# A change to a kernel

A Trainium2 kernel in raw Bass. Each change is traced through the code before it is run; then its result is given, and at the end why.

## The inputs

From the reference program:

~~~python
D_MODEL = 1024
BATCH = 1
SEQ = 256
DEPTH = 2
N_MIXERS = 2
N_A_LAYERS = (DEPTH + 1) // 2
N_B_LAYERS = DEPTH // 2
CHUNK = 128
GATE_WIDTH = D_MODEL
GATE_GROUPS = 8
GATE_GROUP_DIM = GATE_WIDTH // GATE_GROUPS
WINDOW_DILATIONS = ((128, 1), (512, 4), (2048, 16))
N_DIL_GROUPS = len(WINDOW_DILATIONS)
ATT_HEADS = 8
HEAD_DIM = 64
ATT_WIDTH = ATT_HEADS * HEAD_DIM
N_BUCKETS = 32
MAX_EXACT = N_BUCKETS // 2
REL_MAX_DISTANCE = max(w for w, _ in WINDOW_DILATIONS)
D_FF = 4 * D_MODEL
EPS = 1e-6
NEG_INF = -1e30
CHUNK_2 = 64
POOL_WINDOWS = (2, 4, 8, 16)
N_POOL_GROUPS = len(POOL_WINDOWS)
POOL_GROUP_DIM = D_MODEL // N_POOL_GROUPS
CONV_WIDTH = 3
D_FF_2 = ((8 * D_MODEL // 3 + 255) // 256) * 256
N_SUB = 3
N_MOD = 3
RMS_EPS = 1e-6
N_POOL_LAYERS = (DEPTH + 1) // 2
N_CONV_LAYERS = DEPTH // 2
_drawn_inputs = setup_inputs
def setup_inputs(seed=0):
    out = dict(first_inputs(seed))
    for name, value in second_inputs(seed + 1).items():
        if name != "x":
            out[name + "_2"] = value
    return out
def setup_inputs(seed=0):
    import zlib
    import numpy as np
    out = dict(_drawn_inputs(seed))
    spreads = {}
    factors = {'a_ln_b': 4.474}
    for name, (base, spread) in spreads.items():
        noise = np.random.default_rng([zlib.crc32(name.encode()), seed]).standard_normal(out[name].shape)
        drawn = base * np.exp(spread * noise) if base else spread * noise
        out[name] = __import__('jax').numpy.asarray(drawn.astype(out[name].dtype))
    for name, factor in factors.items():
        out[name] = (out[name] * factor).astype(out[name].dtype)
    return out
~~~

## The kernel

This version passes the check below. Parts that the changes do not touch are left out, as marked.

~~~python
from contextlib import ExitStack
import math
import numpy as np
import concourse.bass as bass
from concourse import mybir
ALU = mybir.AluOpType
ACT = mybir.ActivationFunctionType
AX_X = mybir.AxisListType.X
F32 = mybir.dt.float32
F32R = mybir.dt.float32r
P = 128
D = 1024
KT = D // P
TOKENS = 256
TT = TOKENS // P
SLAB = 2048
UPK = 4
UPN = SLAB // UPK
DOWNK = SLAB // D
RING = 5
LEAD = 3
FILL = 4
NORM_FILLS = TT * KT // FILL
# ... lines 24 to 27 left out
COLS = D // 2
# ... lines 29 to 45 left out
CONV_W = 3
ROWS = {}
for _name, _n in (("mix", 2 * KT), ("mlp", 2 * KT), ("norm", 6 * KT), ("convw", CONV_W * KT), ("bs", GROUPS), ("c", KT)):
    ROWS[_name] = (sum(n for _, n in ROWS.values()), _n)
N_ROWS = sum(n for _, n in ROWS.values())
# ... lines 51 to 84 left out
    both = np.concatenate([full[:, :P, :], full[:, P:, P:]], axis=2)
    return np.ascontiguousarray(both.transpose(1, 0, 2).astype(np.float32))
class Phase:
    def __init__(self, slab, up, tr, split, norm):
        self.slab, self.up, self.tr, self.split, self.norm = slab, up, tr, split, norm
def mid_fill(p, name, c):
    return p.tr + NORM_FILLS + TT * c + min(max(c - 1, 0), MOD_FILLS * len(MODS.get(name, ())))
# ... lines 92 to 96 left out
def plan():
    def fused(name, slabs, chunks):
        fills = NORM_FILLS + TT * chunks + MOD_FILLS * len(MODS.get(name, ()))
        return name, slabs * chunks, chunks, fills, TT * chunks, 1
    parts = [
        ("setup", 0, 0, 3, 0, 0),
        ("gate_in", 8, 4, NORM_FILLS, 0, 1),
        ("positions", 0, 0, GROUPS, 0, 0),
        ("gate_out", 4, 0, NORM_FILLS, NORM_FILLS, 0),
        fused("mlp0", 4, MLP_CHUNKS),
        ("qkv", 18, 9, NORM_FILLS + 6 * TT, 0, 1),
        ("attn", 0, 0, 6 * PAIRS, 0, 0),
        ("attn_out", 2, 0, 0, 0, 0),
        fused("mlp1", 4, MLP_CHUNKS),
        ("final1", 0, 0, 0, 0, 1),
        fused("ffn0", 3, FFN_CHUNKS),
# ... lines 113 to 120 stand in the diff
    at, c = {}, [0, 0, 0, 0, 0]
    for name, *n in parts:
        at[name] = Phase(*c)
        c = [a + b for a, b in zip(c, n)]
    at["end"] = Phase(*c)
    return at
def build(nc, x, mix_norm_g, mlp_norm_g, final_norm_g, a_w_in, a_ln_g, a_ln_b, a_w_s, a_b_s, a_w_out,
# ... lines 128 to 130 left out
    at = plan()
    N_SLABS = at["end"].slab
    ctx = ExitStack()
    with ctx:
        def sb(name, shape, dt=F32):
            return ctx.enter_context(nc.sbuf_tensor(name, shape, dt))
        def sem(name):
            return ctx.enter_context(nc.semaphore(name))
        raw_at = -(-nc.sbuf_base // 32) * 32
        raw = sb("raw", [P, RING, SLAB])
        w_lo = nc.alloc_sbuf_tensor_at("w_lo", [P, RING, SLAB], F32R, offset=raw_at)
        w_hi = sb("w_hi", [P, RING, SLAB], F32R)
        ada_raw = sb("ada_raw", [P, 2, SLAB])
        ada_acc = sb("ada_acc", [P, ADA_COLS])
        res = sb("res", [P, TT, D])
        xn = sb("xn", [P, TT, D])
        xT_at = -(-nc.sbuf_base // 32) * 32
# ... lines 148 to 155 stand in the diff
        ident = flip[:, 1, :]
        ones = sb("ones", [P, P])
        vecT = sb("vecT", [P, N_ROWS])
        adabT = sb("adabT", [P, 2, 72])
        cond = sb("cond", [P, KT])
        sumsq = sb("sumsq", [P, TT, 2])
        msq = sb("msq", [P, TT])
# ... lines 163 to 172 left out
        region = sb("region", [P, 9232])
        g_u = region[:, 0:2048].rearrange("p (t n) -> p t n", t=TT)
        g_v = region[:, 2048:4096].rearrange("p (t n) -> p t n", t=TT)
        ln_g = region[:, 4096:5120]
        ln_b = region[:, 5120:6144]
        ws_raw = region[:, 6144:7168].rearrange("p (g n) -> p g n", g=GROUPS)
        ws_T = region[:, 7168:8192].rearrange("p (g n) -> p g n", g=GROUPS)
        rows = region[0:N_ROWS, 8192:8320]
        rows_b = region[0:72, 8320:8576].rearrange("p (l n) -> p l n", l=2)
        tail = ADA_COLS - NG * VLEN
        rel = ada_acc[0:N_BUCKETS + 1, tail - NG * HEADS:tail]
        mask_sb = ada_acc[0:N_BUCKETS + 1, tail:ADA_COLS].rearrange("p (g n) -> p g n", g=NG)
        bias_v = ada_acc[0:HEADS, tail:ADA_COLS]
        bias_t = ada_acc[:, 5 * D:8 * D].rearrange("p (b e g n) -> p b e g n", b=2, e=2, g=NG)
        qkT = region[:, 0:6144].rearrange("p (f n) -> p f n", f=24)
        v_tok = region[:, 6144:9216].rearrange("p (t n) -> p t n", t=TT)
        gate_B = region[:, 0:3072].rearrange("p (s n) -> p s n", s=3)
        gF = region[:, 4096:5120]
# ... lines 191 to 197 stand in the diff
        acc = ctx.enter_context(nc.psum_tensor("acc", [P, TT, D], F32))
        tr_ps = ctx.enter_context(nc.psum_tensor("tr_ps", [P, 2, 512], F32))
        raw_landed = [sem(f"raw_landed{i}") for i in range(RING)]
        ada_landed = [sem(f"ada_landed{i}") for i in range(2)]
        x_landed, small_landed = sem("x_landed"), sem("small_landed")
        ln_landed, mask_landed = sem("ln_landed"), sem("mask_landed")
        bias_stored = sem("bias_stored")
        bias_landed = [sem(f"bias_landed{i}") for i in range(2)]
        row_landed, gF_landed, ps_landed = sem("row_landed"), sem("gF_landed"), sem("ps_landed")
        ws_landed = sem("ws_landed")
        out_stored = sem("out_stored")
        hi_ready, lo_ready, slab_used = sem("hi_ready"), sem("lo_ready"), sem("slab_used")
        ada_step = sem("ada_step")
        consts_ready, ws_masked = sem("consts_ready"), sem("ws_masked")
        up0_ready, acc_ready = sem("up0_ready"), sem("acc_ready")
        tr_ready, tr_hi, tr_read = sem("tr_ready"), sem("tr_hi"), sem("tr_read")
        y_half, xT_ready = sem("y_half"), sem("xT_ready")
        res_ready, sumsq_ready, rstd_ready = ([sem(f"{n}{t}") for t in range(TT)]
                                              for n in ("res_ready", "sumsq_ready", "rstd_ready"))
        xn_ready = sem("xn_ready")
        msq_ready = sem("msq_ready")
        gelu_done, relu_done, mlp_mid = sem("gelu_done"), sem("relu_done"), sem("mlp_mid")
        var_ready, ln_rstd, vn_ready, mix_ready, gated = (sem("var_ready"), sem("ln_rstd"), sem("vn_ready"),
                                                          sem("mix_ready"), sem("gated"))
        cond_ready = sem("cond_ready")
        bias_ps_ready, bias_sb_ready = sem("bias_ps_ready"), sem("bias_sb_ready")
        qkv_copied = sem("qkv_copied")
        score_ready, logit_ready, prob_ready = sem("score_ready"), sem("logit_ready"), sem("prob_ready")
        norm_ready, bank_shared = sem("norm_ready"), sem("bank_shared")
        pv_ready, o_hi, o_lo = sem("pv_ready"), sem("o_hi"), sem("o_lo")
        silu_done, ffn_mid = sem("silu_done"), sem("ffn_mid")
        mod_ready = sem("mod_ready")
        gate_ps_ready, gate_ready = sem("gate_ps_ready"), sem("gate_ready")
# ... lines 231 to 237 stand in the diff
                                        "conv_in", "ffn3", "final2")}
        XN = {n: i for i, n in enumerate(n for n in NORM if n != "final1")}
        XT = {n: i for i, n in enumerate(n for n in XN if n not in ("pool", "final2"))}
        SUBS = ["ffn0", "pool", "ffn1", "ffn2", "conv_in", "ffn3"]
        up_view = lambda r: r.rearrange("p (k n) -> p k n", k=UPK)
        down_view = lambda r: r.rearrange("p (k n) -> p k n", k=DOWNK)
        ffn_view = lambda r: r.rearrange("p (k h n) -> p k h n", k=UPK, h=2)
        def up_src(w, s, col):
            return w[s * 512:(s + 1) * 512, bass.ds(col, UPN)].rearrange("(k p) n -> p k n", p=P)
        def load_bias(eng, h):
            e, b = h % 2, h // 2 % 2
            for j, n, count in (((0, 0, NG),), ((0, 2, 1), (1, 0, 2)))[e]:
                skew = bass.AP(tensor=bias_rows.tensor, offset=(h * NG + n) * VLEN, ap=[[1, P], [VLEN, count], [1, TOKENS]])
                eng.dma_start(bias_t[:, b, e, j:j + count], skew).then_inc(bias_landed[b], 16)
        def item(i):
            p, r = divmod(i, 4)
            return p, r // 2, r % 2
        def logits_of(t, e):
            src = xn[:, e, 0:NG * TOKENS] if t else mid[:, :, :].rearrange("p t n -> p (t n)")[:, e * NG * P:(e + 1) * NG * P]
            return src.rearrange("p (g n) -> p g n", g=NG)
# ... lines 258 to 263 stand in the diff
            return acc[:, 1, (q - POOLS // 2) * 512:(q - POOLS // 2 + 1) * 512]
        def turned_of(p, e, k):
            flat = ada_raw[:, p % 2, :]
            if k == 0:
                return flat[:, e * NG * TOKENS:(e + 1) * NG * TOKENS].rearrange("p (g n) -> p g n", g=NG)
            if e == 0:
                return flat[:, 2 * NG * TOKENS:2 * NG * TOKENS + NG * P].rearrange("p (g n) -> p g n", g=NG)
            return pre[:, p % 2, 0:NG * P].rearrange("p (g n) -> p g n", g=NG)
        @block.sync
        def _(sp):
            sp.dma_start(res[:, :, :], x.rearrange("b (t p) n -> p (b t) n", p=P)).then_inc(x_landed, 16)
            srcs = {"mix": mix_norm_g.rearrange("l (k p) -> (l k) p", p=P),
                    "mlp": mlp_norm_g.rearrange("l (k p) -> (l k) p", p=P),
                    "norm": norm_g_2.rearrange("l s (k p) -> (l s k) p", p=P),
                    "convw": conv_w_2.rearrange("j w (k p) -> (j w k) p", p=P),
                    "bs": a_b_s[0],
                    "c": c_2.rearrange("b (k p) -> (b k) p", p=P)}
            for name, (r0, n) in ROWS.items():
# ... lines 282 to 284 left out
            def load(g, src, view):
                slot = g % RING
                if g >= RING:
                    sp.wait_ge(slab_used, g - RING + 1)
                dst = view(raw[:, slot, :])
                for h in range(2):
                    if len(src.shape) == 4:
                        part = (slice(None), slice(None), h)
# ... lines 293 to 295 left out
                    sp.dma_start(dst[part], src[part]).then_inc(raw_landed[slot], 16)
# ... lines 297 to 314 left out
            def mlp(name, layer):
                g = at[name].slab
                def up(g, j):
# ... lines 318 to 390 left out
        def _(pool):
# ... lines 392 to 407 left out
            def root_of(src, by, op, t, ready):
                nc.gpsimd.tensor_scalar(msq[:, t:t + 1], src, by, EPS, op, ALU.add).then_inc(msq_ready, 1)
# ... lines 410 to 426 left out
        def _(act):
            def split_hi(n):
                if n < N_SLABS:
                    slot = n % RING
                    act.wait_ge(raw_landed[slot], 32 * (n // RING + 1))
                    nc.scalar.activation(w_hi[:, slot, :], raw[:, slot, :], ACT.Copy).then_inc(hi_ready, 1)
            def ahead(g):
                split_hi(g + LEAD)
            def hi_part(dst, tr):
                act.wait_ge(tr_ready, tr + 1)
                src = tr_ps[:, tr % 2, 0:dst.shape[1] * P].rearrange("p (f n) -> p f n", n=P)
                nc.scalar.activation(dst, src, ACT.Copy).then_inc(tr_hi, 1)
            def squares(n, t):
                for c in range(2):
# ... lines 441 to 444 left out
                    cols = slice(c * COLS, (c + 1) * COLS)
                    nc.scalar.activation(xn[:, t, cols], res[:, t, cols], ACT.Square, scale=D ** -0.5,
                                         accum_out=sumsq[:, t, c:c + 1]).then_inc(sumsq_ready[t], 1)
            def norm_out(name, t, gain_of):
                for b in range(KT // FILL):
                    fill = at[name].tr + (KT // FILL) * t + b
                    act.wait_ge(tr_ready, fill + 1)
# ... lines 452 to 461 left out
                    a.then_inc(tr_read, 1)
            def enter(name, gain_of, before=(), after=(), sub=None):
                norms = [NORM[name]] if name != "ffn0" else [NORM["final1"], NORM["ffn0"]]
                for g in before:
                    ahead(g)
                for n in norms:
                    squares(n, 0)
                if sub is not None:
                    act.wait_ge(mod_ready, sub + 1)
                if gain_of is not None:
                    norm_out(name, 0, gain_of)
                for n in norms:
                    squares(n, 1)
                if gain_of is not None:
                    norm_out(name, 1, gain_of)
                for g in after:
                    ahead(g)
# ... lines 479 to 489 left out
            act.wait_ge(tr_read, 1)
            c0 = ROWS["c"][0]
            nc.scalar.activation(cond[:, :], vecT[:, c0:c0 + KT], ACT.Silu).then_inc(cond_ready, 1)
# ... lines 493 to 497 left out
            for c in range(4):
                ahead(g)
                dst = (g_v, g_u)[c // 2]
                for t in range(TT):
                    if t == 0:
                        act.wait_ge(up0_ready, c + 1)
                    else:
                        act.wait_ge(slab_used, g + 2)
# ... lines 506 to 515 left out
            def mlp(name):
# ... lines 517 to 519 left out
                def hidden(c, t, g):
                    if t == 0:
                        act.wait_ge(up0_ready, p.up + c + 1)
                    else:
                        act.wait_ge(slab_used, g + 2)
                    nc.scalar.activation(pre[:, t, :], up_ps[:, t, :], ACT.Relu).then_inc(relu_done, 1)
# ... lines 526 to 559 left out
            for c in range(6):
# ... lines 561 to 565 left out
                for t in range(TT):
                    if t == 0:
                        act.wait_ge(up0_ready, p.up + c + 1)
                    else:
                        act.wait_ge(slab_used, g + 2)
                    nc.scalar.activation(stage[c % 3][:, t, 0:UPN], up_ps[:, t, :], ACT.Copy).then_inc(qkv_copied, 1)
                ahead(g + 1)
            for b in range(3):
# ... lines 574 to 579 left out
                for t in range(TT):
                    if t == 0:
                        act.wait_ge(up0_ready, p.up + 6 + b + 1)
                    else:
                        act.wait_ge(slab_used, g + 2)
# ... lines 585 to 596 left out
            def copy_probs(i):
# ... lines 598 to 600 left out
                for k in range(t + 1):
                    tr = p.tr + attn_fill(i) + k
                    act.wait_ge(tr_ready, tr + 1)
# ... lines 604 to 606 left out
                    nc.scalar.activation(dst, tr_ps[:, tr % 2, 0:NG * P].rearrange("p (g n) -> p g n", g=NG), ACT.Copy)\
                        .then_inc(tr_read, 1)
            def out_hi(pair):
                act.wait_ge(pv_ready, pair + 1)
                nc.scalar.activation(hT_hi[:, pair, :], up_ps[:, 1, 0:TOKENS], ACT.Copy).then_inc(o_hi, 1)
# ... lines 612 to 629 left out
            def ffn(name):
                p = at[name]
                unit0 = ADA_AT.get(name)
                def gates(c, t, g):
                    if t == 0:
                        act.wait_ge(up0_ready, p.up + c + 1)
                    else:
                        act.wait_ge(slab_used, g + 2)
                    nc.scalar.activation(pre[:, t, 0:HALF], up_ps[:, t, 0:HALF], ACT.Silu).then_inc(silu_done, 1)
# ... lines 639 to 670 left out
            enter("ffn0", affine(0), [last("ffn0") - 1], [last("ffn0")], 0)
            ffn("ffn0")
            enter("pool", None)
            def scaled_means(q):
                act.wait_ge(means_ready, q + 1)
                for f in range(2):
                    k = 2 * q + f
                    a = nc.scalar.activation(pool_y[:, k, :], means_of(q)[:, f * TOKENS:(f + 1) * TOKENS],
                                             ACT.Copy, scale=gain[:, 1, k:k + 1])
                a.then_inc(means_scaled, 1)
            def means_hi(q):
                act.wait_ge(pool_moved, q + 1)
                k = slice(2 * q, 2 * q + 2)
                nc.scalar.activation(xT_hi[:, k, :], pool_y[:, k, :], ACT.Copy).then_inc(pool_hi, 1)
# ... lines 685 to 688 left out
                means_hi(q - 1)
            means_hi(POOLS - 1)
            ahead(last("pool"))
            enter("ffn1", affine(2), (), [last("ffn1")], 2)
            ffn("ffn1")
            enter("ffn2", affine(3), (), [last("ffn2")], 3)
            ffn("ffn2")
# ... lines 696 to 724 stand in the diff
            enter("final2", None)
        @block.vector
        def _(dve):
            steps = [0]
            def own(ins):
                ins.then_inc(dve_step, 1)
                steps[0] += 1
                dve.wait_ge(dve_step, steps[0])
            def split_lo(n):
                if n < N_SLABS:
                    slot = n % RING
                    dve.wait_ge(hi_ready, n + 1)
                    nc.vector.tensor_tensor(w_lo[:, slot, :], raw[:, slot, :], w_hi[:, slot, :].bitcast(F32),
                                            ALU.subtract).then_inc(lo_ready, 1)
            def ahead(g):
                split_lo(g + LEAD)
            def lo_part(hi, lo, tr, h):
                dve.wait_ge(tr_hi, h + 1)
                src = tr_ps[:, tr % 2, 0:lo.shape[1] * P].rearrange("p (f n) -> p f n", n=P)
                nc.vector.tensor_tensor(lo, src, hi.bitcast(F32), ALU.subtract).then_inc(tr_read, 1)
            def scale_tokens(n, t):
                dve.wait_ge(rstd_ready[t], n + 1)
                for c in range(2):
                    cols = slice(c * COLS, (c + 1) * COLS)
                    nc.vector.tensor_scalar(xn[:, t, cols], res[:, t, cols], rstd[:, t:t + 1], None, ALU.mult)\
                        .then_inc(xn_ready, 1)
            def norm_split(name, t, ks=range(0, KT, 2)):
                for k in ks:
                    fill = (KT // FILL) * t + k // FILL
                    if k % FILL == 0:
                        dve.wait_ge(y_half, NORM_FILLS * XT[name] + fill + 1)
                    else:
                        dve.wait_ge(tr_read, at[name].tr + fill + 1)
                    src = xn[:, t, k * P:(k + 2) * P].rearrange("p (k n) -> p k n", n=P)
                    hi, lo = xT_hi[:, k:k + 2, t * P:(t + 1) * P], xT_lo[:, k:k + 2, t * P:(t + 1) * P]
                    own(nc.vector.tensor_copy(hi, src))
                    nc.vector.tensor_tensor(lo, src, hi.bitcast(F32), ALU.subtract).then_inc(xT_ready, 1)
            def enter(name, products, before=(), after=(), last_norm=None):
                for c in range(2):
                    products(0, c)
                for g in before:
                    ahead(g)
                if last_norm is not None:
                    last_norm(0)
                    for c in range(2):
                        products(1, c)
                scale_tokens(NORM[name], 0)
                if last_norm is None:
                    products(1, 0)
                if name in XT:
                    norm_split(name, 0, (0, 2))
                if last_norm is None:
                    products(1, 1)
                else:
                    last_norm(1)
                if name in XT:
                    norm_split(name, 0, (4, 6))
                scale_tokens(NORM[name], 1)
                if name in XT:
                    norm_split(name, 1)
                for g in after:
                    ahead(g)
# ... lines 787 to 800 left out
            def mod_sums(name, c):
# ... lines 802 to 805 left out
                dve.wait_ge(tr_ready, fill + 1)
                nc.vector.tensor_reduce(mod_sum[:, q * FILL:(q + 1) * FILL],
                                        tr_ps[:, fill % 2, :].rearrange("p (f n) -> p f n", n=P),
                                        AX_X, ALU.add).then_inc(tr_read, 1)
# ... lines 810 to 812 left out
                dve.wait_ge(tr_read, fill + 1)
# ... lines 814 to 820 left out
            def residual(g, product, gate=None, sub=None):
                def products(t, c):
                    if sub is not None and (t, c) == (0, 0):
                        dve.wait_ge(gate_ready, sub + 1)
                    if (t, c) == (TT - 1, 1):
                        dve.wait_ge(slab_used, g + 1)
                    else:
                        dve.wait_ge(acc_ready, 3 * product + 2 * t + c + 1)
                    cols = slice(c * COLS, (c + 1) * COLS)
# ... lines 830 to 834 left out
                    nc.vector.tensor_tensor(res[:, t, cols], res[:, t, cols], src, ALU.add).then_inc(res_ready[t], 1)
                return products
            last = lambda name: at[name].slab - 1
            for n, dst in ((0, vecT[:, :]), (1, adabT[:, 0, :]), (2, adabT[:, 1, :])):
                dve.wait_ge(tr_ready, n + 1)
                nc.vector.tensor_copy(dst, tr_ps[:, n % 2, 0:dst.shape[1]]).then_inc(tr_read, 1)
            dve.wait_ge(tr_read, 3)
# ... lines 842 to 848 left out
            for c in range(4):
                ahead(g)
                if c == 1:
                    p = at["positions"]
                    for q in range(GROUPS):
                        dve.wait_ge(tr_ready, p.tr + q + 1)
                        nc.vector.tensor_copy(ws_T[:, q, :], tr_ps[:, (p.tr + q) % 2, 0:P]).then_inc(tr_read, 1)
# ... lines 856 to 869 left out
                if c == 2:
                    dve.wait_ge(ln_landed, 32)
                    for t in range(TT):
# ... lines 873 to 876 left out
                        nc.vector.tensor_tensor(g_v[:, t, :], g_v[:, t, :], ln_b, ALU.add).then_inc(vn_ready, 1)
# ... lines 878 to 880 left out
            for t in range(TT):
                dve.wait_ge(mix_ready, t + 1)
                for q in range(GROUPS):
                    cols = slice(q * P, (q + 1) * P)
# ... lines 885 to 926 left out
            for c in range(6):
                g = p.slab + 2 * c
                ahead(g)
                for n in ((), (c - 1,), (c - 1, c))[c % 3]:
                    for t in range(TT):
                        tr = tr0 + TT * n + t
                        dve.wait_ge(tr_ready, tr + 1)
                        nc.vector.tensor_copy(qkT[:, 4 * n:4 * n + 4, t * P:(t + 1) * P],
                                              tr_ps[:, tr % 2, :].rearrange("p (f n) -> p f n", n=P))\
                            .then_inc(tr_read, 1)
# ... lines 937 to 959 left out
            def normalise(i):
# ... lines 961 to 963 left out
                if i >= 4:
                    dve.wait_ge(tr_ready, at["attn"].tr + attn_fill(i - 4) + t + 1)
                src = logits_of(t, e)[:, :, 0:P * (t + 1)]
                nc.vector.tensor_scalar(probs_of(t, e).rearrange("p (g n) -> p g n", g=NG), src, rden[:, i:i + 1], None,
                                        ALU.mult).then_inc(norm_ready, 1)
# ... lines 969 to 985 left out
            def final(name, dst, t, ready):
                dve.wait_ge(rstd_ready[t], NORM[name] + 1)
                for c in range(2):
                    cols = slice(c * COLS, (c + 1) * COLS)
                    nc.vector.scalar_tensor_tensor(out=dst[:, t, cols], in0=res[:, t, cols], scalar=rstd[:, t:t + 1],
                                                   in1=gF[:, cols], op0=ALU.mult, op1=ALU.mult).then_inc(ready, 1)
# ... lines 992 to 1002 left out
            def ffn(name, sub):
# ... lines 1004 to 1007 left out
                def gated_mid(c, t):
                    dve.wait_ge(silu_done, 2 * (f0 + c) + t + 1)
                    nc.vector.tensor_tensor(mid[:, t, 0:HALF], pre[:, t, 0:HALF], up_ps[:, t, HALF:UPN],
                                            ALU.mult).then_inc(ffn_mid, 1)
# ... lines 1012 to 1052 left out
            enter("ffn0", residual(last("ffn0"), 3), [last("ffn0") - 1], [last("ffn0")], block_norm)
            ffn("ffn0", 0)
            enter("pool", residual(last("pool"), 4, 0.5, 0), ())
            dve.wait_ge(sums_ready, 1)
            def moved_means(q):
                dve.wait_ge(means_scaled, q + 1)
                for f in range(2):
                    n = 2 * q + f
                    y = pool_y[:, n, :]
                    a = nc.vector.scalar_tensor_tensor(out=y, in0=up_ps[:, q // 2, (q % 2) * TOKENS:(q % 2 + 1) * TOKENS],
                                                       scalar=mod[:, 1, n:n + 1], in1=y, op0=ALU.mult, op1=ALU.add)
                a.then_inc(pool_moved, 1)
            def means_lo(q):
                dve.wait_ge(pool_hi, q + 1)
                k = slice(2 * q, 2 * q + 2)
                nc.vector.tensor_tensor(xT_lo[:, k, :], pool_y[:, k, :], xT_hi[:, k, :].bitcast(F32), ALU.subtract)\
# ... lines 1069 to 1074 left out
            ahead(last("pool"))
            enter("ffn1", residual(last("ffn1"), 5, 1.0, 1), (), [last("ffn1")])
            ffn("ffn1", 2)
            enter("ffn2", residual(last("ffn2"), 6, 0.5, 2), (), [last("ffn2")])
            ffn("ffn2", 3)
            enter("conv_in", residual(last("conv_in"), 7, 0.5, 3), (), [last("conv_in")])
            p = at["conv_in"]
# ... lines 1082 to 1130 stand in the diff
            dve.wait_ge(gF_landed, 32)
            products = residual(last("final2"), 9, 0.5, 5)
            for t in range(TT):
                for c in range(2):
                    products(t, c)
            for t in range(TT):
                final("final2", xn, t, xn_ready)
        @block.tensor
        def _(pe):
            def mm(dst, a, b, start=False, stop=False):
                return nc.tensor.matmul(dst, a, b, start=start, stop=stop, skip_group_check=True)
            def up_tile(g, s, t, qs=range(UPK), x0=None):
                slot = g % RING
                a = slice(t * P, (t + 1) * P)
                for q in qs:
                    k = s * UPK + q
                    if x0 is not None and k % 2 == 0:
                        pe.wait_ge(xT_ready, x0 + KT // 2 * t + k // 2 + 1)
                    b = slice(q * UPN, (q + 1) * UPN)
                    mm(up_ps[:, t, :], xT_hi[:, k, a], w_hi[:, slot, b], start=(k == 0))
                    mm(up_ps[:, t, :], xT_hi[:, k, a], w_lo[:, slot, b])
                    last = mm(up_ps[:, t, :], xT_lo[:, k, a], w_hi[:, slot, b], stop=(k == KT - 1))
                return last
            def up_chunk(g, free=None, between=None):
                for s in range(2):
                    pe.wait_ge(lo_ready, g + s + 1)
                    for t in range(TT):
                        if s == 0 and free is not None:
                            pe.wait_ge(free[0], free[1] + t)
                        last = up_tile(g + s, s, t)
                        if (s, t) == (1, 0):
                            last.then_inc(up0_ready, 1)
                        if between is not None:
                            between(s, t)
                    last.then_inc(slab_used, 1)
            def down_tile(g, t, hi, lo, k0, start, cs=range(2), stop=False):
                slot = g % RING
# ... lines 1168 to 1184 left out
            def down_slab(g, hi, lo, k0, start, ready=None):
                pe.wait_ge(lo_ready, g + 1)
                for t in range(TT):
                    if ready is not None:
                        pe.wait_ge(tr_read, ready[0] + (t + 1) * ready[1])
                    last = down_tile(g, t, hi, lo, k0, start)
                last.then_inc(slab_used, 1)
            def down_last(g, hi, lo, k0, start, ready=None, between=None, pairs=False):
                for t in range(TT):
                    if ready is not None:
                        pe.wait_ge(tr_read, ready[0] + (t + 1) * ready[1])
                    if t == 0:
                        pe.wait_ge(lo_ready, g + 1)
                        if pairs:
                            pe.wait_ge(o_lo, PAIRS // 2)
                    last = down_tile(g, t, hi, lo, k0, start)
                    if t == 1:
                        last.then_inc(slab_used, 1)
                    else:
                        pe.wait_ge(lo_ready, g + 2)
                        if pairs:
                            pe.wait_ge(o_lo, PAIRS)
                    last = down_halves(g + 1, t, hi, lo, k0 + 2, between if t else None)
                last.then_inc(slab_used, 1)
            def bank(tr):
                if tr >= 2:
                    pe.wait_ge(tr_read, tr - 1)
                return tr_ps[:, tr % 2, :]
            def turn(src, t, f0, n, tr, order=ident):
# ... lines 1214 to 1217 left out
                last.then_inc(tr_ready, 1)
            def turn_tokens(src, f, tr):
                dst = bank(tr)
                for t in range(TT):
                    last = nc.tensor.transpose(dst[:, t * P:(t + 1) * P], src[:, t, f * P:(f + 1) * P], ident)
                last.then_inc(tr_ready, 1)
            def turn_norm(name, t):
                for b in range(KT // FILL):
                    pe.wait_ge(xn_ready, 4 * XN[name] + 2 * t + b + 1)
                    if (t, b) == (0, 0):
                        pe.wait_ge(tr_read, at[name].tr)
                    turn(xn, t, b * FILL, FILL, at[name].tr + (KT // FILL) * t + b)
            def first_chunk(name, turned=True):
                g = at[name].slab
                x0 = TT * KT // 2 * XT[name]
                if not turned:
                    turn_norm(name, 0)
                pe.wait_ge(lo_ready, g + 1)
                up_tile(g, 0, 0, x0=x0)
                pe.wait_ge(lo_ready, g + 2)
                up_tile(g + 1, 1, 0, range(0, 2), x0)
                turn_norm(name, 1)
                up_tile(g + 1, 1, 0, range(2, UPK), x0).then_inc(up0_ready, 1)
                up_tile(g, 0, 1, x0=x0).then_inc(slab_used, 1)
                up_tile(g + 1, 1, 1, x0=x0).then_inc(slab_used, 1)
            pe.wait_ge(consts_ready, 6)
            pe.wait_ge(small_landed, 16 * (len(ROWS) + 1))
            for n, src in ((0, rows), (1, rows_b[:, 0, :]), (2, rows_b[:, 1, :])):
                if n >= 2:
                    pe.wait_ge(tr_read, n - 1)
                w = src.shape[0]
                nc.tensor.transpose(tr_ps[:, n % 2, 0:w], src, ident[0:w, 0:w]).then_inc(tr_ready, 1)
            g = at["gate_in"].slab
            first_chunk("gate_in", turned=False)
            for c in range(1, 4):
                up_chunk(g + 2 * c, free=(gelu_done, 2 * (c - 1) + 1))
                if c == 1:
                    p = at["positions"]
                    pe.wait_ge(ws_masked, 1)
                    pe.wait_ge(tr_read, p.tr)
                    for q in range(GROUPS):
                        nc.tensor.transpose(bank(p.tr + q)[:, 0:P], ws_raw[:, q, :], ident).then_inc(tr_ready, 1)
# ... lines 1260 to 1283 left out
            def modulation(name, c):
# ... lines 1285 to 1295 left out
                last.then_inc(tr_ready, 1)
# ... lines 1297 to 1307 left out
            def mlp(name, after, early=True):
# ... lines 1309 to 1314 left out
                def between(c, s, t):
# ... lines 1316 to 1333 left out
                pe.wait_ge(lo_ready, gb + 4)
                down_tile(gb + 3, 0, hT_hi, hT_lo, 2, False)
                turn_mid(c, 0)
                down_tile(gb + 3, 1, hT_hi, hT_lo, 2, False).then_inc(slab_used, 1)
# ... lines 1338 to 1365 left out
            pe.wait_ge(tr_read, p.tr)
# ... lines 1367 to 1387 left out
            def turn_probs(i):
# ... lines 1389 to 1391 left out
                for k in range(t + 1):
# ... lines 1393 to 1396 left out
                    last.then_inc(tr_ready, 1)
            def attend(pair):
                pe.wait_ge(tr_read, p.tr + 6 * (pair + 1))
# ... lines 1400 to 1421 left out
            def enter(name):
                for m in GATES.get(name, ())[:1]:
                    gate(m)
                turn_norm(name, 0)
            def ffn(name, after):
# ... lines 1427 to 1432 left out
                def between(c, s, t):
# ... lines 1434 to 1454 left out
                pe.wait_ge(lo_ready, gb + 3)
                down_tile(gb + 2, 0, hT_hi, hT_lo, 0, False)
                turn_mid(c, 1)
                pe.wait_ge(lo_ready, gb + 4)
                pe.wait_ge(tr_read, ready + 3)
                down_halves(gb + 3, 0, hT_hi, hT_lo, 2)
                down_tile(gb + 2, 1, hT_hi, hT_lo, 0, False).then_inc(slab_used, 1)
                pe.wait_ge(tr_read, ready + 4)
                down_halves(gb + 3, 1, hT_hi, hT_lo, 2,
                            (lambda: enter(after)) if after in XT else None).then_inc(slab_used, 1)
# ... lines 1465 to 1484 left out
            pe.wait_ge(tr_read, p.tr)
# ... lines 1486 to 1495 left out
            pe.wait_ge(lo_ready, p.slab + 1)
            slot = p.slab % RING
            for t in range(TT):
                for q in range(POOLS):
                    pe.wait_ge(pool_lo, q + 1)
                    for kk in range(2):
                        k = 2 * q + kk
                        for n, (x_part, w_part) in enumerate(((xT_hi, w_hi), (xT_hi, w_lo), (xT_lo, w_hi))):
                            last = mm(acc[:, t, q * 256:(q + 1) * 256], x_part[:, k, t * P:(t + 1) * P],
                                      w_part[:, slot, k * 256:(k + 1) * 256], start=(kk == 0 and n == 0),
                                      stop=(kk == 1 and n == 2))
                    if q % 2 and (t, q) != (TT - 1, POOLS - 1):
                        last.then_inc(acc_ready, 1)
            last.then_inc(slab_used, 1)
            enter("ffn1")
            ffn("ffn1", "ffn2")
# ... lines 1512 to 1537 stand in the diff
        "ffn_w_out_2", "pool_w_2", "pool_scale_2", "conv_w_in_2", "conv_w_2", "conv_w_out_2", "final_g_2"]
def kernel(**inputs):
    import concourse.bacc as bacc
    from concourse.bass_utils import run_bass_kernel_spmd
    nc = bacc.Bacc("TRN2", target_bir_lowering=False, num_devices=1, dynamic_dma_scratch_size=64)
    arrays, args = {}, []
    for name in _INS:
# ... lines 1545 to 1549 left out
    out = nc.dram_tensor("out", (1, TOKENS, D), F32, kind="ExternalOutput").ap()
# ... lines 1551 to 1554 left out
~~~

## The check

Each version is built for the chip and then run in the instruction-level simulator with its race detector on. The run must end, and the outputs must be finite and agree with the reference within bounds. A version can fail by a data race, a semaphore race, a deadlock, NaN or inf, wrong values, a read of memory that it has not written, or a refusal by the build. The simulator fills memory that was never written with NaN and refuses most reads of bytes that still belong to an earlier tile. The race detector takes semaphore waits and drains, with what follows from them, as order. Queue order serves between TensorE's matmuls and transposes, except in the row-tile case below; on another engine it does not order a compute instruction's write after an earlier compute instruction's read, whatever the distance. It also counts as data races, when nothing orders them, two engines on one PSUM bank and 32-partition quadrant, reads included; two matmuls from different row tiles of one tiling mode into one bank and quadrant; and two Pool instructions in which different Q7 cores both read or both write the same 16 partitions, the cores being counted from each operand's start partition. A wait on an engine's compute instruction covers its earlier compute instructions. Most reads of SBUF or PSUM bytes last written under another tensor's name are refused, padding included.

## Change 1, to the kernel above

~~~diff
--- before.py
+++ after.py
@@ -113,8 +113,8 @@
         ("pool", 1, 0, 0, 0, 1),
         fused("ffn1", 3, FFN_CHUNKS),
         fused("ffn2", 3, FFN_CHUNKS),
-        ("conv_in", 12, 6, NORM_FILLS, 0, 1),
-        ("conv_out", 4, 0, 2 * KT, 0, 0),
+        ("conv_in", 12, 2, NORM_FILLS, 0, 1),
+        ("conv_out", 4, 0, 2, 0, 0),
         fused("ffn3", 3, FFN_CHUNKS),
         ("final2", 0, 0, 0, 0, 1),
     ]
@@ -148,8 +148,12 @@
         xT_hi = sb("xT_hi", [P, KT, TOKENS], F32R)
         xT_lo = sb("xT_lo", [P, KT, TOKENS], F32R)
         probs_n = nc.alloc_sbuf_tensor_at("probs_n", [P, 2 * KT * TOKENS], F32, offset=xT_at)
+        mid_at = -(-nc.sbuf_base // 32) * 32
         mid = sb("mid", [P, TT, UPN])
+        conv_hi4 = nc.alloc_sbuf_tensor_at("conv_hi4", [P, 4, TOKENS], F32R, offset=mid_at)
+        pre_at = -(-nc.sbuf_base // 32) * 32
         pre = sb("pre", [P, TT, UPN])
+        conv_lo4 = nc.alloc_sbuf_tensor_at("conv_lo4", [P, 4, TOKENS], F32R, offset=pre_at)
         hT_hi = sb("hT_hi", [P, 4, TOKENS], F32R)
         hT_lo = sb("hT_lo", [P, 4, TOKENS], F32R)
         flip = sb("flip", [P, 2, P])
@@ -191,7 +195,6 @@
         pool_y = region[:, 4096:6144].rearrange("p (k n) -> p k n", k=KT)
         ps_B = region[:, 6144:7168]
         pool_w = region[:, 7168:7168 + POOLS * 3 * P].rearrange("p (w n) -> p w n", w=POOLS)
-        b_tok = region[:, 3072:5120].rearrange("p (t n) -> p t n", t=TT)
         uT = region[:, 5120:5120 + KT * (TOKENS + 2)].rearrange("p (k n) -> p k n", k=KT)
         conv = region[:, 7184:7184 + KT * TOKENS].rearrange("p (k n) -> p k n", k=KT)
         up_ps = ctx.enter_context(nc.psum_tensor("up_ps", [P, TT, UPN], F32))
@@ -231,7 +234,7 @@
         pool_landed, sums_ready, pool_hi, pool_lo = sem("pool_landed"), sem("sums_ready"), sem("pool_hi"), sem("pool_lo")
         means_ready, means_scaled, pool_moved = sem("means_ready"), sem("means_scaled"), sem("pool_moved")
         conv_copied, u_ready, conv_hi, conv_lo = sem("conv_copied"), sem("u_ready"), sem("conv_hi"), sem("conv_lo")
-        conv_step = sem("conv_step")
+        conv_step, block_ready, conv_gated = sem("conv_step"), sem("block_ready"), sem("conv_gated")
         dve_step = sem("dve_step")
         block = ctx.enter_context(nc.Block())
         NORM = {n: at[n].norm for n in ("gate_in", "mlp0", "qkv", "mlp1", "final1", "ffn0", "pool", "ffn1", "ffn2",
@@ -258,6 +261,12 @@
         def probs_of(t, e):
             c0 = (0, 2 * NG * P)[t] + e * NG * P * (t + 1)
             return probs_n[:, c0:c0 + NG * P * (t + 1)]
+        def block_of(n):
+            return up_ps[:, n // 2, (n % 2) * TOKENS:(n % 2 + 1) * TOKENS]
+        def pair_of(h):
+            return up_ps[:, h, :].rearrange("p (k n) -> p k n", k=2)
+        def conv_parts(k):
+            return (hT_hi, hT_lo, k) if k < 4 else (conv_hi4, conv_lo4, k - 4)
         def means_of(q):
             if q < POOLS // 2:
                 return tr_ps[:, q, :]
@@ -696,29 +705,42 @@
             enter("conv_in", affine(4), (), [last("conv_in")], 4)
             p = at["conv_in"]
             g = p.slab
+            def pair_wait(order, h):
+                if h == 0:
+                    act.wait_ge(block_ready, order + 1)
+                else:
+                    act.wait_ge(slab_used, g + 2)
+            def conv_high(k):
+                hi, lo, i = conv_parts(k)
+                act.wait_ge(conv_gated, k // 2 + 1)
+                nc.scalar.activation(hi[:, i:i + 2, :], conv[:, k:k + 2, :], ACT.Copy).then_inc(conv_hi, 1)
             for c in range(6):
                 ahead(g)
-                if c // 2 != 1:
-                    dst = xn if c < 2 else b_tok
+                if c == 0:
                     for t in range(TT):
                         if t == 0:
-                            act.wait_ge(up0_ready, p.up + c + 1)
+                            act.wait_ge(up0_ready, p.up + 1)
                         else:
                             act.wait_ge(slab_used, g + 2)
-                        nc.scalar.activation(dst[:, t, (c % 2) * UPN:(c % 2 + 1) * UPN], up_ps[:, t, :], ACT.Copy)\
+                        nc.scalar.activation(xn[:, t, 0:UPN], up_ps[:, t, :], ACT.Copy).then_inc(conv_copied, 1)
+                if c == 1:
+                    for h in range(2):
+                        pair_wait(0, h)
+                        nc.scalar.activation(uT[:, 4 + 2 * h:6 + 2 * h, CONV_W - 1:], pair_of(h), ACT.Copy)\
                             .then_inc(conv_copied, 1)
-                if c == 4:
-                    for k in range(KT):
-                        act.wait_ge(tr_ready, at["conv_out"].tr + k + 1)
-                        nc.scalar.activation(uT[:, k, CONV_W - 1:], tr_ps[:, (at["conv_out"].tr + k) % 2, 0:TOKENS],
+                if c == 3:
+                    for f in range(2):
+                        tr = at["conv_out"].tr + f
+                        act.wait_ge(tr_ready, tr + 1)
+                        nc.scalar.activation(uT[:, 2 * f:2 * f + 2, CONV_W - 1:],
+                                             tr_ps[:, tr % 2, :].rearrange("p (k n) -> p k n", k=2),
                                              ACT.Copy).then_inc(tr_read, 1)
-                if c < 5:
-                    ahead(g + 1)
+                ahead(g + 1)
+                if c >= 4:
+                    for k in range(0, 4, 2):
+                        conv_high(4 * (c - 4) + k)
                 g += 2
-            for k in range(0, KT, 2):
-                act.wait_ge(tr_read, at["conv_out"].tr + KT + k + 2)
-                nc.scalar.activation(xT_hi[:, k:k + 2, :], conv[:, k:k + 2, :], ACT.Copy).then_inc(conv_hi, 1)
-            for k in range(-1, 3):
+            for k in range(3):
                 ahead(g + k)
             enter("ffn3", affine(5), (), [last("ffn3")], 5)
             ffn("ffn3")
@@ -1082,49 +1104,63 @@
             own(nc.vector.memset(uT[:, :, 0:CONV_W - 1], 0.0))
             g = p.slab
             q = at["conv_out"]
+            def pair_wait(order, h):
+                if h == 0:
+                    dve.wait_ge(block_ready, order + 1)
+                else:
+                    dve.wait_ge(slab_used, g + 2)
+            def taps(k0):
+                w0 = ROWS["convw"][0]
+                for j in reversed(range(CONV_W)):
+                    for k in range(k0, k0 + 4):
+                        tap = vecT[:, w0 + KT * j + k:w0 + KT * j + k + 1]
+                        if j == CONV_W - 1:
+                            a = nc.vector.tensor_scalar(conv[:, k, :], uT[:, k, j:j + TOKENS], tap, None, ALU.mult)
+                        else:
+                            dve.wait_ge(conv_step, CONV_W * k0 + 4 * (CONV_W - 2 - j) + k - k0 + 1)
+                            a = nc.vector.scalar_tensor_tensor(out=conv[:, k, :], in0=uT[:, k, j:j + TOKENS],
+                                                               scalar=tap, in1=conv[:, k, :], op0=ALU.mult,
+                                                               op1=ALU.add)
+                        a.then_inc(conv_step, 1)
+            def conv_split(k):
+                hi, lo, i = conv_parts(k)
+                dve.wait_ge(conv_hi, k // 2 + 1)
+                nc.vector.tensor_tensor(lo[:, i:i + 2, :], conv[:, k:k + 2, :], hi[:, i:i + 2, :].bitcast(F32),
+                                        ALU.subtract).then_inc(conv_lo, 1)
             for c in range(6):
                 ahead(g)
-                if c // 2 == 1:
+                if c == 2:
+                    dve.wait_ge(conv_copied, 2)
                     for t in range(TT):
-                        cols = slice((c % 2) * UPN, (c % 2 + 1) * UPN)
-                        dve.wait_ge(conv_copied, 4)
                         if t == 0:
-                            dve.wait_ge(up0_ready, p.up + c + 1)
+                            dve.wait_ge(up0_ready, p.up + 1 + 1)
                         else:
                             dve.wait_ge(slab_used, g + 2)
-                        nc.vector.tensor_tensor(xn[:, t, cols], xn[:, t, cols], up_ps[:, t, :], ALU.mult)\
+                        nc.vector.tensor_tensor(xn[:, t, 0:UPN], xn[:, t, 0:UPN], up_ps[:, t, :], ALU.mult)\
                             .then_inc(u_ready, 1)
+                if c == 3:
+                    dve.wait_ge(tr_read, q.tr + 2)
+                    taps(0)
                 if c == 4:
-                    w0 = ROWS["convw"][0]
-                    for j in reversed(range(CONV_W)):
-                        for k in range(KT):
-                            tap = vecT[:, w0 + KT * j + k:w0 + KT * j + k + 1]
-                            if j == CONV_W - 1:
-                                dve.wait_ge(tr_read, q.tr + k + 1)
-                                a = nc.vector.tensor_scalar(conv[:, k, :], uT[:, k, j:j + TOKENS], tap, None, ALU.mult)
-                            else:
-                                dve.wait_ge(conv_step, KT * (CONV_W - 2 - j) + k + 1)
-                                a = nc.vector.scalar_tensor_tensor(out=conv[:, k, :], in0=uT[:, k, j:j + TOKENS],
-                                                                   scalar=tap, in1=conv[:, k, :], op0=ALU.mult,
-                                                                   op1=ALU.add)
-                            a.then_inc(conv_step, 1)
-                if c < 5:
-                    ahead(g + 1)
+                    dve.wait_ge(u_ready, 4)
+                    taps(4)
+                ahead(g + 1)
+                if c == 3:
+                    dve.wait_ge(conv_copied, 4)
+                    for h in range(2):
+                        pair_wait(1, h)
+                        u = uT[:, 4 + 2 * h:6 + 2 * h, CONV_W - 1:]
+                        nc.vector.tensor_tensor(u, u, pair_of(h), ALU.mult).then_inc(u_ready, 1)
+                if c >= 4:
+                    dve.wait_ge(conv_step, 4 * CONV_W * (c - 3))
+                    for h in range(2):
+                        k = 4 * (c - 4) + 2 * h
+                        pair_wait(c - 2, h)
+                        nc.vector.tensor_tensor(conv[:, k:k + 2, :], conv[:, k:k + 2, :], pair_of(h), ALU.mult)\
+                            .then_inc(conv_gated, 1)
+                        conv_split(k)
                 g += 2
-            dve.wait_ge(conv_step, CONV_W * KT)
-            def conv_split(k):
-                dve.wait_ge(conv_hi, k // 2 + 1)
-                nc.vector.tensor_tensor(xT_lo[:, k:k + 2, :], conv[:, k:k + 2, :], xT_hi[:, k:k + 2, :].bitcast(F32),
-                                        ALU.subtract).then_inc(conv_lo, 1)
-            for k in range(KT):
-                tr = q.tr + KT + k
-                dve.wait_ge(tr_ready, tr + 1)
-                nc.vector.tensor_tensor(conv[:, k, :], conv[:, k, :], tr_ps[:, tr % 2, 0:TOKENS], ALU.mult)\
-                    .then_inc(tr_read, 1)
-                if k % 2 and k > 1:
-                    conv_split(k - 3)
-            conv_split(KT - 2)
-            for k in range(-1, 3):
+            for k in range(3):
                 ahead(g + k)
             enter("ffn3", residual(last("ffn3"), 8, 1.0, 4), (), [last("ffn3")])
             ffn("ffn3", 5)
@@ -1512,26 +1548,46 @@
             ffn("ffn2", "conv_in")
             p = at["conv_in"]
             q = at["conv_out"]
+            def block_chunk(g, free):
+                for s in range(2):
+                    slot = (g + s) % RING
+                    pe.wait_ge(lo_ready, g + s + 1)
+                    for n in range(4):
+                        if s == 0 and n % 2 == 0:
+                            pe.wait_ge(free[0], free[1 + n // 2])
+                        for i in range(UPK):
+                            k = s * UPK + i
+                            cols = slice(i * UPN + n * P, i * UPN + (n + 1) * P)
+                            mm(block_of(n), w_hi[:, slot, cols], xT_hi[:, k, :], start=(k == 0 and n % 2 == 0))
+                            mm(block_of(n), w_lo[:, slot, cols], xT_hi[:, k, :])
+                            last = mm(block_of(n), w_hi[:, slot, cols], xT_lo[:, k, :], stop=(k == KT - 1 and n % 2 == 1))
+                        if s == 1 and n == 1:
+                            last.then_inc(block_ready, 1)
+                    last.then_inc(slab_used, 1)
             g = p.slab
-            free = [None, (conv_copied, 1), (conv_copied, 3), (u_ready, 1), (u_ready, 3), (conv_copied, 5)]
-            for c in range(6):
-                if c == 0:
-                    first_chunk("conv_in")
-                else:
-                    up_chunk(g, free=free[c])
-                g += 2
-                if c == 4:
-                    for k in range(KT):
-                        turn_tokens(xn, k, q.tr + k)
-            pe.wait_ge(conv_copied, 8)
-            pe.wait_ge(tr_read, q.tr + KT)
-            for k in range(KT):
-                turn_tokens(b_tok, k, q.tr + KT + k)
+            first_chunk("conv_in")
+            block_chunk(g + 2, (conv_copied, 1, 2))
+            for t in range(TT):
+                pe.wait_ge(conv_copied, 3 + t)
+            up_chunk(g + 4)
+            pe.wait_ge(u_ready, 2)
+            for f in range(2):
+                dst = bank(q.tr + f)
+                for i in range(2):
+                    for t in range(TT):
+                        k = 2 * f + i
+                        last = nc.tensor.transpose(dst[:, (TT * i + t) * P:(TT * i + t + 1) * P],
+                                                   xn[:, t, k * P:(k + 1) * P], ident)
+                last.then_inc(tr_ready, 1)
+            block_chunk(g + 6, (u_ready, 1, 2))
+            block_chunk(g + 8, (u_ready, 3, 4))
+            block_chunk(g + 10, (conv_gated, 1, 2))
+            g = q.slab
             for k in range(2):
                 pe.wait_ge(conv_lo, k + 1)
-                down_slab(g + k, xT_hi, xT_lo, 2 * k, k == 0)
+                down_slab(g + k, hT_hi, hT_lo, 2 * k, k == 0)
             pe.wait_ge(conv_lo, 4)
-            down_last(g + 2, xT_hi, xT_lo, 4, False, between=lambda: enter("ffn3"))
+            down_last(g + 2, conv_hi4, conv_lo4, 0, False, between=lambda: enter("ffn3"))
             ffn("ffn3", "final2")
 _INS = ["x", "mix_norm_g", "mlp_norm_g", "final_norm_g", "a_w_in", "a_ln_g", "a_ln_b", "a_w_s", "a_b_s", "a_w_out",
         "b_w_qkv", "b_w_out", "rel_bias", "w_up", "w_down", "c_2", "ada_w_2", "ada_b_2", "norm_g_2", "ffn_w_in_2",
~~~

### Trace

1. The hunks in order.
   - plan: `conv_in` up count goes 6→2 and `conv_out` fills go 16→2.
   - Allocation: `conv_hi4` is laid over `mid`, `conv_lo4` over `pre`.
   - Views: `b_tok` is removed.
   - Semaphores: `block_ready` and `conv_gated` are added.
   - Helpers: `block_of`, `pair_of` and `conv_parts` are added.
   - ACT: chunk 0 goes to `xn`, chunk 1 to `uT[4:8]`, two fills to `uT[0:4]`, and highs go into `hT_hi`/`conv_hi4`.
   - DVE: taps in two halves, gating straight from `up_ps`, lows into `hT_lo`/`conv_lo4`.
   - PE: `block_chunk` with weights stationary, four transposes per fill, and the down product from the new operands.

2. Counts. `up0_ready` is raised by `first_chunk` once and by `up_chunk(g + 4)` once, so 2 matches. The DVE wait `p.up + 1 + 1` is the second. `tr_ready` is raised twice and `tr_read` twice (ACT, c==3), so 2 matches, and `enter("ffn3")` finds `tr_read` at its base. The fill total falls by 14, an even number, so the bank parity of later fills stays.

3. Is `block_chunk` the right product? Stationary `w_hi[:, slot, i*512+n*128 ...]` is [128 k, 128 features] and moving `xT_hi[:, k, :]` is [128 k, 256 tokens], so the output is [128, 256], feature-major. `block_of(n)` is half of bank n//2, and 256 fp32 columns stay within one 2 KiB bank. Both operands are SBUF F32R, and the three hi/lo terms are kept.

4. Accumulation bits. `start=(k == 0 and n % 2 == 0)`: n=0, i=0 clears the whole bank's bits and sets columns 0–255. n=1, k=0 has no start and finds columns 256–511 clear, so it overwrites. The Trainium skill's PSUM page gives exactly this idiom for two groups with disjoint columns. At s=1 (k=4..7) no start occurs, so both halves accumulate. n=2 does the same for bank 1. The only stop is on the odd half, the last write into the bank. The values are right.

5. Bank reuse in `up_ps`.
   - Chunk 1 waits `conv_copied` 1 before n=0 and 2 before n=2, the ACT copies of banks 0 and 1.
   - Chunk 2 waits 3 and 4, raised by ACT's `pair_of` copies.
   - Chunk 3 waits `u_ready` 1, 2 (DVE, c==2), chunk 4 waits 3, 4, and chunk 5 waits `conv_gated` 1, 2.
   - ffn3's first writes follow `pe.wait_ge(conv_lo, 4)`, which is after the fourth gating on DVE.
   - Readers of bank 0 wait `block_ready`, raised at (s,n)=(1,1) when only bank 1 remains to be written. Readers of bank 1 wait `slab_used, g + 2`. No shared bank is open.

6. `block_ready` order: chunks 1, 3, 4, 5 give 1, 2, 3, 4. The waits are order 0 (ACT c==1), 1 (DVE c==3) and `c - 2` = 2, 3, so ≥1, 2, 3, 4. The closure's `g` is the loop's current one: at c==5 it is p.slab+10 and `slab_used` 12 past the base.

7. Could ACT's early `uT[:, 4:8, 2:]` write at c==1 meet an old user of region 6152–7184, or the memset? `ps_B` and `pool_w` belong to the pool stage, and ACT has since passed `enter("conv_in")`. The memset touches only columns 0:2. It is also ordered: chunk 1's s=1 needs `lo_ready` for slab +3, which DVE splits in `ahead(g)` after the memset's `own`.

8. Transposes. After `u_ready` 2, fill f holds k=2f and 2f+1, with t at columns (2i+t)*128. The ACT view "(k n)" with k=2 has n=256, so `uT[:, 2f:2f+2, 2:]` gets tokens in order. `bank` waits `tr_read` for the fill two back. Feature order: A is columns 0–511 through `xn` and 512–1023 as k=4..7. B follows in chunks 2 and 3, and the gate in chunks 4 and 5, as the removed code consumed them.

9. Taps. For k0=0, j=2 raises 1..4. j=1 waits `0 + 0 + k + 1`, k=3 being 4. j=0 waits 5..8 and ends at 12. For k0=4, the waits run from 13 and the end is 24. `taps(0)` waits `tr_read, q.tr + 2`. `taps(4)` waits `u_ready` 4, after DVE's own in-place multiplies, which waited `conv_copied` 4. The gating waits `12*(c-3)`: 12 for k 0..3 and 24 for k 4..7. These waits supply the same-engine read-after-write order that the VectorE page demands. Each tensor_tensor has at most one PSUM input.

10. Is there a cycle? Slab offsets from p.slab:
    - DVE at c==0 splits +3, +4; c==1 splits +5, +6; c==2 splits +7, +8; c==3 splits +9 and, after `taps(0)`, +10.
    - At c==3 ACT splits +9 (needs `slab_used` 5), then waits for the fills. These need only `u_ready` 2, from DVE c==2. Chunk 3 needs +6, +7, which are split.
    - At c==4 ACT splits +11, +12 (needs `slab_used` 7, 8, chunk 3 complete) before `conv_high(0)`. DVE splits both before it gates. Chunk 4 needs +8, +9 and chunk 5 +10, +11, all split earlier.
    - At c==5 +13 needs `slab_used` 9 and +14 needs 10, both from chunk 4. The tail `range(3)` gives +15, +16, +17, the old `range(-1, 3)` having given +14 too. No cycle appears.

11. Split handshake. DVE gates k, raises `conv_gated`, and waits `conv_hi` k//2+1. ACT's `conv_high` waits `conv_gated` k//2+1. For k=0, 2, 4, 6 these are 1..4 on both sides. PE waits `conv_lo` 1 for hT 0,1 and 2 for hT 2,3. `conv_lo` 4 covers `down_last`, whose first slab starts at 0 and second at `k0 + 2` = 2. The body of `down_tile` is left out, but mlp and ffn call it with the same four-tile layout.

12. Aliases. `mid` is 2*512*4 = 4096 bytes and `conv_hi4` 4*256*4 = 4096, at the rounded base taken before `mid`. `pre` and `conv_lo4` match likewise. Every byte of both is written under its new name before PE reads it. ffn2's last readers of `mid`, `pre` and `hT` precede through `conv_gated` and PE's chunks. ffn3's writers follow its `up0_ready` or `tr_ready`, after `down_last` in PE order, and the printed ffn lines write `mid` and `pre` anew before reading.

13. `xT_hi`/`xT_lo` are read until chunk 5. Nothing in conv now writes them, and ffn3's `norm_split` comes after `acc_ready` of the down product. `xn[:, :, 0:512]` is next overwritten by DVE's gated products after `acc_ready`, later than the transposes.

14. Removed waits. `conv_copied` now ends at 4 instead of 8, and no printed wait asks for more than 4. Sync's loads, including the second `gF` load over the old `b_tok` bytes, are left out, so a stale count there cannot be checked.

15. Weighing: no fault was found in the printed lines. The riskiest new access is the half-bank accumulation in `block_chunk` with its reads by pair, closed by `start=(k == 0 and n % 2 == 0)`, the waits in `pair_wait` and the `free` waits. The next is `conv_hi4` over `mid`, closed by `act.wait_ge(conv_gated, ...)`. The remaining doubt is an unseen sync wait. The forecast is a pass.

Verdict before the run: it passes the check (chance of passing: 88 in 100).

### Result

The version passed the check. It also gave the right result on a Trainium2 chip.

## Why change 1 passed

A near version failed with a data race:

~~~text
PsumBankConflict: PSUM bank conflict (core 0): Activation READ(up_ps) and the earlier PE WRITE(up_ps) both use PSUM bank 0, partitions 0-31, and nothing orders them: the earlier instruction is PE instruction #5634 and engine Activation is only synchronized with PE instructions through #5622.
Prior Instruction I-11619 :  PE Matmult out=[dt.float32@up_ps_set+256:[[1024, 128], [1, 256]]] in=[dt.float32r@xT_lo_set+1792:[[2048, 128], [1, 256]], dt.float32r@w_hi_set+9856:[[10240, 128], [1, 128]]] start_tensor_calc=False stop_tensor_calc=True tile_size=(128, 128) tile_position=(0, 0)  update:S[block_ready]++1
[cut]
~~~

From that version to this one (the hunks that bear on the fault; 2 others are left out):

~~~diff
--- before.py
+++ after.py
@@ -264,4 +264,6 @@
         def block_of(n):
             return up_ps[:, n // 2, (n % 2) * TOKENS:(n % 2 + 1) * TOKENS]
+        def pair_of(h):
+            return up_ps[:, h, :].rearrange("p (k n) -> p k n", k=2)
         def conv_parts(k):
             return (hT_hi, hT_lo, k) if k < 4 else (conv_hi4, conv_lo4, k - 4)
@@ -704,12 +706,12 @@
             p = at["conv_in"]
             g = p.slab
-            def block_wait(order, n):
-                if n < 3:
-                    act.wait_ge(block_ready, 3 * order + n + 1)
+            def pair_wait(order, h):
+                if h == 0:
+                    act.wait_ge(block_ready, order + 1)
                 else:
                     act.wait_ge(slab_used, g + 2)
             def conv_high(k):
                 hi, lo, i = conv_parts(k)
-                act.wait_ge(conv_gated, k + 2)
+                act.wait_ge(conv_gated, k // 2 + 1)
                 nc.scalar.activation(hi[:, i:i + 2, :], conv[:, k:k + 2, :], ACT.Copy).then_inc(conv_hi, 1)
             for c in range(6):
@@ -723,7 +725,8 @@
                         nc.scalar.activation(xn[:, t, 0:UPN], up_ps[:, t, :], ACT.Copy).then_inc(conv_copied, 1)
                 if c == 1:
-                    for n in range(4):
-                        block_wait(0, n)
-                        nc.scalar.activation(uT[:, 4 + n, CONV_W - 1:], block_of(n), ACT.Copy).then_inc(conv_copied, 1)
+                    for h in range(2):
+                        pair_wait(0, h)
+                        nc.scalar.activation(uT[:, 4 + 2 * h:6 + 2 * h, CONV_W - 1:], pair_of(h), ACT.Copy)\
+                            .then_inc(conv_copied, 1)
                 if c == 3:
                     for f in range(2):
@@ -1102,7 +1105,7 @@
             g = p.slab
             q = at["conv_out"]
-            def block_wait(order, n):
-                if n < 3:
-                    dve.wait_ge(block_ready, 3 * order + n + 1)
+            def pair_wait(order, h):
+                if h == 0:
+                    dve.wait_ge(block_ready, order + 1)
                 else:
                     dve.wait_ge(slab_used, g + 2)
@@ -1140,23 +1143,21 @@
                     taps(0)
                 if c == 4:
-                    dve.wait_ge(u_ready, 6)
+                    dve.wait_ge(u_ready, 4)
                     taps(4)
                 ahead(g + 1)
                 if c == 3:
-                    dve.wait_ge(conv_copied, 6)
-                    for n in range(4):
-                        block_wait(1, n)
-                        u = uT[:, 4 + n, CONV_W - 1:]
-                        nc.vector.tensor_tensor(u, u, block_of(n), ALU.mult).then_inc(u_ready, 1)
+                    dve.wait_ge(conv_copied, 4)
+                    for h in range(2):
+                        pair_wait(1, h)
+                        u = uT[:, 4 + 2 * h:6 + 2 * h, CONV_W - 1:]
+                        nc.vector.tensor_tensor(u, u, pair_of(h), ALU.mult).then_inc(u_ready, 1)
                 if c >= 4:
                     dve.wait_ge(conv_step, 4 * CONV_W * (c - 3))
-                    for n in range(4):
-                        k = 4 * (c - 4) + n
-                        block_wait(c - 2, n)
-                        nc.vector.tensor_tensor(conv[:, k, :], conv[:, k, :], block_of(n), ALU.mult)\
+                    for h in range(2):
+                        k = 4 * (c - 4) + 2 * h
+                        pair_wait(c - 2, h)
+                        nc.vector.tensor_tensor(conv[:, k:k + 2, :], conv[:, k:k + 2, :], pair_of(h), ALU.mult)\
                             .then_inc(conv_gated, 1)
-                        if n == 3:
-                            conv_split(k - 3)
-                    conv_split(4 * (c - 4) + 2)
+                        conv_split(k)
                 g += 2
             for k in range(3):
@@ -1561,5 +1562,5 @@
                             mm(block_of(n), w_lo[:, slot, cols], xT_hi[:, k, :])
                             last = mm(block_of(n), w_hi[:, slot, cols], xT_lo[:, k, :], stop=(k == KT - 1 and n % 2 == 1))
-                        if s == 1 and n < 3:
+                        if s == 1 and n == 1:
                             last.then_inc(block_ready, 1)
                     last.then_inc(slab_used, 1)
~~~

The easiest place to break is that two feature blocks share one PSUM bank: `block_of(n)` is half of bank `n // 2`. A reader released after block 0 would meet the matmuls of block 1 in the same bank. This version releases bank 0 only at `if s == 1 and n == 1:`. By then only blocks 2 and 3, in bank 1, are still to be written. `pair_of(h)` reads the whole bank, and bank 1 waits `slab_used, g + 2`.

The near version raised `block_ready` for every `n < 3` and read `block_of(n)` after `3 * order + n + 1`. The message shows Activation synchronized through PE #5622, while the write at `up_ps_set+256` is #5634. The difference of 12 is one block's half: UPK = 4 steps of three matmuls. So the read is block 0's copy at `c == 1`, released by block 0's last matmul and running against block 1's last matmul in bank 0. Disjoint columns do not help. The checker's rule, shared by the Trainium skill's PSUM page, is per bank and 32-partition quadrant.

Accumulation holds through `start=(k == 0 and n % 2 == 0)`, one clear per bank with disjoint columns. Overwriting is held back by the `free` waits: 1, 2 on `conv_copied`; 1, 2 then 3, 4 on `u_ready`; 1, 2 on `conv_gated`. Chunk 2, which has no `free`, is held by `pe.wait_ge(conv_copied, 3 + t)`.

The trace in hindsight. The forecast was right. Step 5 decided it: `block_ready` is raised when only bank 1 remains to be written, and bank 1's readers wait for the slab. Step 4 closed the shared clear of the bits, and step 6 the wait values 1 to 4. Recounted: taps end at 12 and 24, `conv_copied` ends at 4, fills fall by 14, and the tail splits +15 to +17. Step 11 rested on the left-out body of `down_tile`, and step 14 left the sync loads open, the `gF` load among them. The passing run settles both for the simulator, and the chip run gave the right result.

To carry over. When matmul outputs are packed two to a PSUM bank on the same 32-partition quadrants, check that the semaphore releasing a reader on another engine is raised after the last write to the bank on those quadrants, and that, where their accumulation groups are open at once, only the first group there carries `start`.
